# A change to a kernel

A Trainium2 kernel in raw Bass. Each change is traced through the code before it is run; then its result is given, and at the end why.

## The inputs

From the reference program:

~~~python
D_MODEL = 1024
BATCH = 1
SEQ = 512
DEPTH = 1
DEC_BATCH = 8
DEC_SEQ = 1
PAST_LEN = 1024
PAGE_SIZE = 128
MIX_WIDTH = D_MODEL
H_M = 4
MIX_M = MIX_WIDTH // 2
DH_M = MIX_M // H_M
H_A = 4
MIX_A = MIX_WIDTH - MIX_M
DH_A = MIX_A // H_A
H_IDX = 4
D_IDX = 64
TOPK_MAX = 256
N_MEM = 256
H_C = 4
DH_C = D_MODEL // H_C
D_FF = ((8 * D_MODEL // 3 + 127) // 128) * 128
CONV_W = 3
CHUNK = 128
Q_BLOCK = 128
ROPE_THETA = 10000.0
EPS = 1e-6
N_IN = 4 * MIX_M + 2 * H_M + 3 * MIX_A + H_IDX * D_IDX + D_IDX + H_IDX
kernel_name = 'hymba_mlstm_dsa_memxattn_convffn_step'
~~~

The reference program's inputs, by name, type and shape:

~~~text
x_prompt: float32 [1, 512, 1024]
x_sample: float32 [8, 1, 1024]
mem_prompt: float32 [1, 256, 1024]
cache_k: float32 [1, 80, 128, 4, 128]
cache_v: float32 [1, 80, 128, 4, 128]
cache_idx_k: float32 [1, 80, 128, 64]
cache_mem_k: float32 [1, 8, 256, 4, 256]
cache_mem_v: float32 [1, 8, 256, 4, 256]
state_mlstm_c: float32 [1, 8, 4, 128, 128]
state_mlstm_n: float32 [1, 8, 4, 128]
state_mlstm_m: float32 [1, 8, 4]
state_conv: float32 [1, 8, 2, 5632]
page_table: int32 [8, 8]
norm_mix: float32 [1, 1024]
w_in: float32 [1, 1024, 3916]
b_if: float32 [1, 8]
mlstm_norm: float32 [1, 512]
q_norm: float32 [1, 128]
k_norm: float32 [1, 128]
w_out: float32 [1, 1024, 1024]
norm_cross: float32 [1, 1024]
norm_mem: float32 [1, 1024]
w_cq: float32 [1, 1024, 1024]
w_ck: float32 [1, 1024, 1024]
w_cv: float32 [1, 1024, 1024]
w_co: float32 [1, 1024, 1024]
cq_norm: float32 [1, 256]
ck_norm: float32 [1, 256]
norm_ffn: float32 [1, 1024]
w_up: float32 [1, 1024, 5632]
conv_w: float32 [1, 3, 5632]
conv_b: float32 [1, 5632]
w_down: float32 [1, 2816, 1024]
~~~

## The kernel

This version passes the check below. Parts that the changes do not touch are left out, as marked.

~~~python
import numpy as np
from contextlib import ExitStack
import concourse.bass as bass
from concourse import mybir
F32 = mybir.dt.float32
F32R = mybir.dt.float32r
I32 = mybir.dt.int32
U32 = mybir.dt.uint32
ALU = mybir.AluOpType
ACT = mybir.ActivationFunctionType
AX = mybir.AxisListType.X
P = 128
D = 1024
KT = D // P
SEQ = 512
NTT = SEQ // P
B = 8
T = SEQ + B
# ... lines 19 to 25 left out
NFT = DFF // P
# ... lines 27 to 53 left out
def build(nc, A, O, last_stage=99):
    with ExitStack() as ctx:
# ... lines 56 to 69 left out
        ahi = sb("ahi", [P, KT, T], F32R)
        alo = sb("alo", [P, KT, T], F32R)
        ident = sb("ident", [P, P])
# ... lines 73 to 83 left out
        gains = sb("gains", [P, 82])
        cwrows = sb("cwrows", [2 * NFT, 3, P])
        cw = sb("cw", [P, 3, 2 * NFT])
# ... lines 87 to 90 left out
        epsc = sb("epsc", [P, 1])
# ... lines 92 to 95 left out
        G_MIX, G_CROSS, G_MEM, G_FFN, G_CQ, G_ML, G_CB = 0, 8, 16, 24, 32, 34, 38
        R0 = cursor[0]
        def reg(name, shape, at, dt=F32):
            return nc.alloc_sbuf_tensor_at(name, shape, dt, offset=R0 + 4 * at)
# ... lines 100 to 126 left out
        row_ss = tiny[:, 112:117]
        mem_in = reg("mem_in", [P, 2, D], 30048)
        mk_t = reg("mk_t", [P, 2, D], 16576)
        mv_t = reg("mv_t", [P, 2, D], 18656)
        kvT = reg("kvT", [P, 2, NMEM], 23904)
        hmhi = nc.alloc_sbuf_tensor_at("hmhi", [P, KT, NMEM], F32R, offset=ahi_at)
        hmlo = nc.alloc_sbuf_tensor_at("hmlo", [P, KT, NMEM], F32R, offset=ahi_at + 4 * KT * T)
        s_scr = reg("s_scr", [P, 4, 2, B, H], 7400)
        s_sum = reg("s_sum", [P, 4, 2, B], 7656)
        sg = reg("sg", [B * NPG, 2048], 30048)
        ikc = reg("ikc", [D_IDX, B * NPG, 32], 23904)
        x_in = reg("x_in", [P, NTT, D], 4160)
        xs_in = reg("xs_in", [B, D], 8320)
# ... lines 140 to 145 stand in the diff
        m_rot = reg("m_rot", [P, NTT, 3 * P], 8320)
        ms_rot = reg("ms_rot", [B, 3 * P], 9856)
        m_tmp = reg("m_tmp", [P, 2, 5 * D_IDX], 10240)
        iqT = reg("iqT", [P, 3, SEQ], 10880)
        PS = ctx.enter_context(nc.psum_tensor("PS", [P, 8, 512], F32))
        PJ = [PS[:, 0:2, :], PS[:, 2:4, :]]
        TA, TB, XA, XB = (PS[:, b, :] for b in (4, 5, 6, 7))
        consts_in, x_in_s = sem("consts_in"), sem("x_in_s")
        consts_made, vec_ready = sem("consts_made"), sem("vec_ready")
        raw_full = [sem("raw_full0"), sem("raw_full1")]
# ... lines 156 to 159 left out
        xT_turned, xT_ready, sq_ready, sq_used = sem("xT_turned"), sem("xT_ready"), sem("sq_ready"), sem("sq_used")
        rstd_ready, hs_ready, nhi_ready, nlo_ready = (
            sem("rstd_ready"), sem("hs_ready"), sem("nhi_ready"), sem("nlo_ready"))
        v_step, a_step = sem("v_step"), sem("a_step")
        bank_full = [sem(f"bank{b}_full") for b in range(4)]
        bank_read = [sem(f"bank{b}_read") for b in range(4)]
        BANKS = [TA, TB, XA, XB]
        filled, taken = [0] * 4, [0] * 4
        def pe_bank(pe, b):
            if filled[b]:
                pe.wait_ge(bank_read[b], filled[b])
            filled[b] += 1
            return BANKS[b]
        def rd_bank(eng, b):
            taken[b] += 1
            eng.wait_ge(bank_full[b], taken[b])
            return BANKS[b]
# ... lines 177 to 181 left out
        def S(ins, s=None):
            signal(nc.scalar, ins, a_step if s is None else s)
        def V(ins, s=None):
            signal(nc.vector, ins, v_step if s is None else s)
# ... lines 186 to 198 left out
        def pe_sumsq(pe, stage, k, squares, width):
            pe.wait_ge(sq_ready, KT * stage + k + 1)
# ... lines 201 to 206 left out
        def act_rstd(act, stage, out, width, n):
            act.wait_ge(sq_used, KT * (stage + 1))
            w = width // 2
            for half in range(2):
                S(nc.scalar.activation(out[:, half * w:(half + 1) * w], BANKS[half][:, 0:w], ACT.Ln, bias=epsc[:],
                                       scale=1.0 / n), bank_read[half])
            S(nc.scalar.activation(out[:, 0:width], out[:, 0:width], ACT.Exp, scale=-0.5), rstd_ready)
        def vec_norm(dve, stage, src, r, g0, h, width, lo=None):
            hi, lo = (ahi, alo) if lo is None else lo
            dve.wait_ge(rstd_ready, stage + 1)
            for k in range(KT + 1):
                if k < KT:
                    if KT * stage + k >= 2:
                        dve.wait_ge(nlo_ready, KT * stage + k - 1)
                    nc.vector.scalar_tensor_tensor(h[:, k % 2, 0:width], src[:, k, 0:width], gains[:, g0 + k:g0 + k + 1],
                                                   r[:, 0:width], ALU.mult, ALU.mult).then_inc(hs_ready, 1)
                if k:
                    dve.wait_ge(nhi_ready, KT * stage + k)
                    nc.vector.tensor_tensor(lo[:, k - 1, 0:width], h[:, (k - 1) % 2, 0:width],
                                            hi[:, k - 1, 0:width].bitcast(F32), ALU.subtract).then_inc(nlo_ready, 1)
# ... lines 227 to 250 left out
        def rope(x, t1, t2, out, cos, sin):
# ... lines 252 to 255 left out
            V(nc.vector.tensor_tensor(out[:, :, 0], t1[:, :, 0], t2[:, :, 0], ALU.subtract))
# ... lines 257 to 260 left out
        (misc_tok, gate_abs, gate_ln, iqT_ready, m_rot_ready, iwm_ready, rl_used, rl_ready, sg_full, ikc_full, s_scr_ready,
         s_sum_ready, srow_ready, halves_ready, rows_found, rt_ready, rs_ready, head_sq, head_ss, head_rstd,
         back_ready, sv_stored, stores, pidx_ready) = (sem(x) for x in (
             "misc_tok gate_abs gate_ln iqT_ready m_rot_ready iwm_ready rl_used rl_ready sg_full ikc_full s_scr_ready "
             "s_sum_ready srow_ready halves_ready rows_found rt_ready rs_ready head_sq head_ss head_rstd "
             "back_ready sv_stored stores pidx_ready").split())
        rt_stored = [sem("rt_stored0"), sem("rt_stored1")]
        heads_turned = sem("heads_turned")
        def pe_misc(pe):
# ... lines 270 to 272 left out
            for tt in range(NTT + 1):
                w = P if tt < NTT else B
                bank = pe_bank(pe, tt % 2)
                for f, rows in ((0, P), (1, P), (2, r)):
                    m = nc.tensor.transpose(bank[0:w, f * P:f * P + rows], z_i[0:rows, f, tt * P:tt * P + w],
                                            ident[0:rows, 0:rows])
                m.then_inc(bank_full[tt % 2], 1)
        def pe_idx_back(pe):
            pe.wait_ge(m_rot_ready, NTT + 1)
            for f in range(3):
                bank = pe_bank(pe, f % 2)
                for tt in range(NTT):
                    m = nc.tensor.transpose(bank[:, tt * P:(tt + 1) * P], m_rot[:, tt, f * P:(f + 1) * P], ident[:])
                m.then_inc(bank_full[f % 2], 1)
            bank = pe_bank(pe, 1)
            for h in range(H):
                m = nc.tensor.transpose(bank[0:D_IDX, h * B:(h + 1) * B], ms_rot[:, h * D_IDX:(h + 1) * D_IDX],
                                        ident[0:B, 0:B])
            m.then_inc(bank_full[1], 1)
            pe.wait_ge(iwm_ready, 1)
            m = nc.tensor.matmul(pe_bank(pe, 0)[:, 0:B * H], ones[0:B, :], tiny[0:B, 64:96], start=True, stop=True)
            m.then_inc(bank_full[0], 1)
        def pe_idx_score(pe, qt):
            pe.wait_ge(iqT_ready, 3)
            n = (qt + 1) * P
            for h in range(H):
                r = D_IDX * (h % 2)
                nc.tensor.matmul(pe_bank(pe, h % 2)[:, 0:n], iqT[r:r + D_IDX, h // 2, qt * P:(qt + 1) * P],
                                 iqT[r:r + D_IDX, 2, 0:n], start=True, stop=True).then_inc(bank_full[h % 2], 1)
        def pe_gather(pe, c):
            pe.wait_ge(sg_full, 16 * (c + 1))
            for g in range(4):
                bank = pe_bank(pe, g % 2)
                for r in range(8):
                    m = nc.tensor.transpose(bank[0:D_IDX, r * D_IDX:(r + 1) * D_IDX],
                                            sg[:, (g * 8 + r) * D_IDX:(g * 8 + r + 1) * D_IDX], ident[0:B * NPG, 0:B * NPG])
                m.then_inc(bank_full[g % 2], 1)
# ... lines 310 to 317 left out
            m.then_inc(bank_full[0], 1)
        def pe_sidx(pe):
            pe.wait_ge(s_sum_ready, 1)
            bank = pe_bank(pe, 0)
            for c in range(4):
                m = nc.tensor.transpose(bank[0:2 * B, c * P:(c + 1) * P], s_sum[:, c].rearrange("p g b -> p (g b)"), ident[:])
            m.then_inc(bank_full[0], 1)
            nc.tensor.matmul(pe_bank(pe, 1)[0:2 * B, 0:1], own[:, 0:2, :].rearrange("r h b -> r (h b)"), tiny[0:B, 41:42],
                             start=True, stop=True).then_inc(bank_full[1], 1)
        def pe_turn(pe, name):
# ... lines 328 to 330 left out
            if name[:2] != "mq":
                bank = pe_bank(pe, 0)
                for tt in range(NTT):
                    m = nc.tensor.transpose(bank[:, tt * P:(tt + 1) * P], z[:, tt * P:(tt + 1) * P], ident[:])
                m.then_inc(bank_full[0], 1)
            if name[:2] != "mv":
                i = 0 if name[:2] == "mk" else 1
                nc.tensor.transpose(pe_bank(pe, i)[0:B, 0:P], z[:, SEQ:T], ident[:]).then_inc(bank_full[i], 1)
        def pe_back(pe, g, h):
# ... lines 340 to 342 left out
            for tt in range(NTT):
                m = nc.tensor.transpose(bank[:, tt * P:(tt + 1) * P], rt[:, j % 2, tt, :], ident[:])
            m.then_inc(bank_full[0], 1)
        def pe_back_s(pe, g):
# ... lines 347 to 349 left out
            for h in range(H):
                m = nc.tensor.transpose(bank[:, h * B:(h + 1) * B], src[:, h * DH:(h + 1) * DH], ident[0:B, 0:B])
            m.then_inc(bank_full[1], 1)
        def act_misc(act):
            for tt in range(NTT + 1):
                bank = rd_bank(act, tt % 2)
                dst, w = (m_tok[:, tt, :], P) if tt < NTT else (ms_tok[:], B)
                S(nc.scalar.copy(dst, bank[0:w, 0:N_MISC]), bank_read[tt % 2])
            act.sem_inc(misc_tok, 1)
        def act_gates(act):
            act.wait_ge(gate_abs, 1)
            S(nc.scalar.activation(tiny[:, 0:20], tiny[:, 0:20], ACT.Exp))
            S(nc.scalar.activation(tiny[:, 0:20], tiny[:, 0:20], ACT.Ln, bias=ones[:, 0:1]), gate_ln)
        def act_idx_back(act):
            for f in range(3):
                bank = rd_bank(act, f % 2)
                S(nc.scalar.copy(iqT[:, f, :], bank[:]), bank_read[f % 2])
                act.sem_inc(iqT_ready, 1)
# ... lines 368 to 372 left out
        def act_idx_score(act, qt):
            n = (qt + 1) * P
            for h in range(H):
# ... lines 376 to 380 left out
                act.sem_inc(rl_ready, 1)
        def act_gather(act, c):
            for g in range(4):
# ... lines 384 to 386 left out
                act.sem_inc(ikc_full, 1)
            S(nc.scalar.activation(s_scr[:, c].rearrange("p g b h -> p (g b h)"), rd_bank(act, 0)[:, 0:2 * B * H],
                                   ACT.Relu), bank_read[0])
            act.sem_inc(s_scr_ready, 1)
        def act_sidx(act):
# ... lines 392 to 397 left out
            act.sem_inc(srow_ready, 1)
        def act_rms_small(act, x, n, sem_in, k, sem_out):
            act.wait_ge(sem_in, k)
            S(nc.scalar.activation(x, x, ACT.Ln, bias=epsc[0:x.shape[0]], scale=1.0 / n))
            S(nc.scalar.activation(x, x, ACT.Exp, scale=-0.5), sem_out)
        def act_turn(act, name):
# ... lines 404 to 422 left out
            if g in ("aq", "ak"):
                act.sem_inc(heads_turned, 1)
# ... lines 425 to 430 left out
        def act_back(act, g, h):
# ... lines 432 to 434 left out
            act.sem_inc(back_ready, 1)
# ... lines 436 to 443 left out
        def vec_misc(dve):
# ... lines 445 to 447 left out
            for tt in range(NTT + 1):
                prompt = tt < NTT
                x, rot, w = (m_tok[:, tt], m_rot[:, tt], P) if prompt else (ms_tok[:], ms_rot[:], B)
                tab = rope_i[:, tt] if prompt else rope_is[:]
                cos, sin = (tab[:, a].unsqueeze(1).to_broadcast([w, 5, D_IDX // 2]) for a in range(2))
# ... lines 453 to 455 left out
                if prompt:
                    V(v.tensor_copy(iw_tok[:, tt], x[:, ROT:ROT + H]))
                V(v.tensor_tensor(gt[0:w, tt], x[:, ROT + H:N_MISC], bif[0:w], ALU.add))
# ... lines 459 to 461 left out
            V(v.tensor_tensor(tiny[0:B, 64:96].rearrange("r (b h) -> r b h", b=B), own[:].rearrange("r h b -> r b h"),
                              ms_tok[:, ROT:ROT + H].unsqueeze(1).to_broadcast([B, B, H]), ALU.mult), iwm_ready)
        def vec_gates(dve):
            f = gt[:, :, H:2 * H]
            dve.wait_ge(gate_ln, 1)
            V(nc.vector.scalar_tensor_tensor(f, f, 0.0, tiny[:, 0:20].rearrange("p (t h) -> p t h", h=H), ALU.min,
                                             ALU.subtract))
        def vec_new_score(dve):
            v = nc.vector
            t = rw[0:B, 2].rearrange("b t d -> b (t d)")[:, 0:256]
            V(v.tensor_tensor(t.rearrange("b (h d) -> b h d", h=H), ms_rot[:, 0:256].rearrange("b (h d) -> b h d", h=H),
                              ms_rot[:, 256:320].unsqueeze(1).to_broadcast([B, H, D_IDX]), ALU.mult))
# ... lines 474 to 522 left out
        def pe_sidx_merge(pe):
            pe.wait_ge(halves_ready, 1)
            nc.tensor.matmul(pe_bank(pe, 2)[0:B, 0:2 * TOPK_S], ident[0:2 * B, B:2 * B],
                             svals[:].rearrange("b a k -> b (a k)"), start=True, stop=True).then_inc(bank_full[2], 1)
# ... lines 527 to 661 left out
        def pool_hooks(pool, n):
            c = {2: 0, 8: 1, 10: 2, 12: 3}.get(n)
            if c is not None:
                if c == 0:
                    pool.wait_ge(pidx_ready, 1)
# ... lines 667 to 687 left out
        SEL = [None, (0, 2), (2, 5), (5, 9)]
# ... lines 689 to 697 left out
        def pool_weights(pool, t):
            s = t % 2
            pool.wait_ge(hi_full[s], mem_base(t) + 1)
            nc.gpsimd.tensor_tensor(wlo[:, s], raw[:, s], whi[:, s].bitcast(F32), ALU.subtract).then_inc(split_full[s], 1)
# ... lines 702 to 769 left out
        def pe_att(pe, i):
            if 0 <= i - 1 < N_ATT:
# ... lines 772 to 776 left out
                m.then_inc(bank_full[0], 1)
            if i < N_ATT:
# ... lines 779 to 781 left out
                nc.tensor.matmul(pe_bank(pe, 2 + i % 2)[:, 0:(qt + 1) * P], z_a[:, h, qt * P:(qt + 1) * P],
                                 z_a[:, H + h, 0:(qt + 1) * P], start=True, stop=True).then_inc(bank_full[2 + i % 2], 1)
# ... lines 784 to 792 left out
        def act_att(act, i):
            if 0 <= i - 1 < N_ATT:
# ... lines 795 to 800 left out
                act.sem_inc(p_turned, 1)
# ... lines 802 to 810 left out
        def vec_att(dve, i):
# ... lines 812 to 818 left out
            if i < N_ATT:
# ... lines 820 to 824 left out
                bias = negm[:] if qt == 0 else selb[:, SEL[qt][0]:SEL[qt][1], :].rearrange("p a b -> p (a b)")
# ... lines 826 to 832 left out
        sp = reg("sp_row", [HB, 2 * P + 1], 24544)[:]
        def pe_satt_rows(pe):
# ... lines 835 to 840 left out
            m.then_inc(bank_full[2], 1)
# ... lines 842 to 880 left out
        def vec_satt_k(dve, b):
# ... lines 882 to 885 left out
            dve.sem_inc(k_used, 2)
        def vec_satt_sum(dve, b):
# ... lines 888 to 891 left out
            dve.sem_inc(sx_a, 1)
        def pe_satt_soft(pe):
# ... lines 894 to 898 left out
            nc.tensor.matmul(bank[0:HB, 2 * P:2 * P + 1], own[:].rearrange("r h b -> r (h b)"), tiny[0:B, 40:41],
                             start=False, stop=True).then_inc(bank_full[2], 1)
        def pe_satt_turn(pe):
# ... lines 902 to 905 left out
            nc.tensor.matmul(bank[:, 2 * HB:3 * HB], aw[0:HB, 1, 0:P], ident[0:HB, 0:HB], start=True,
                             stop=True).then_inc(bank_full[3], 1)
# ... lines 908 to 910 left out
        def vec_satt_soft(dve):
# ... lines 912 to 920 left out
            dve.sem_inc(spT_ready, 1)
# ... lines 922 to 937 left out
        def act_satt_v(act):
            act.wait_ge(v_used, B)
            S(nc.scalar.copy(S64[:, 0:HB], BANKS[1][:, 0:HB]), bank_read[1])
            act.sem_inc(satt_act, 1)
# ... lines 942 to 961 left out
        def pe_ml_prep(pe):
# ... lines 963 to 967 left out
            m.then_inc(bank_full[2], 1)
            pe.wait_ge(ab_ready, 1)
            for i in range(2):
# ... lines 971 to 973 left out
                m.then_inc(bank_full[0], 1)
        def act_ml_prep(act):
            for i in range(2):
                S(nc.scalar.copy(rows[:, i], rd_bank(act, 0)[0:H, :]), bank_read[0])
            act.sem_inc(arow_ready, 1)
# ... lines 979 to 987 left out
        def pe_ml_rows(pe, h):
            pe.wait_ge(mrow_ready, 1)
            for i, r in enumerate((2, 1)):
                nc.tensor.matmul(pe_bank(pe, i)[:], rowsel[0:H, h, :], rows[:, r], start=True,
                                 stop=True).then_inc(bank_full[i], 1)
# ... lines 993 to 1001 left out
        def pe_ml_score(pe, h, st):
            n = SEQ - st * P
            nc.tensor.matmul(pe_bank(pe, 2 + st % 2)[:, 0:n], z_m[:, H + h, st * P:(st + 1) * P],
                             z_m[:, h, st * P:SEQ], start=True, stop=True).then_inc(bank_full[2 + st % 2], 1)
# ... lines 1006 to 1015 left out
        def pe_ml(pe, h):
# ... lines 1017 to 1032 left out
            m.then_inc(bank_full[0], 1)
# ... lines 1034 to 1037 left out
            m.then_inc(bank_full[1], 1)
# ... lines 1039 to 1042 left out
            nc.tensor.matmul(pe_bank(pe, 0)[:], ones[:], hsq[:], start=True, stop=True).then_inc(bank_full[0], 1)
        def act_ml_m(act):
            S(nc.scalar.copy(mb[:], rd_bank(act, 0)[:]), bank_read[0])
            act.sem_inc(mb_ready, 1)
        def act_ml_em(act):
            S(nc.scalar.activation(em[:], rd_bank(act, 1)[:], ACT.Exp, scale=-1.0), bank_read[1])
            act.sem_inc(em_ready, 1)
        def act_ml(act, h):
# ... lines 1051 to 1057 left out
            for st in range(NTT):
# ... lines 1059 to 1061 left out
                bias = ab[:, 0, st, h:h + 1]
# ... lines 1063 to 1065 left out
                act.sem_inc(dd_ready, 1)
# ... lines 1067 to 1093 left out
        def vec_ml(dve, h):
# ... lines 1095 to 1097 left out
            for st in range(NTT):
# ... lines 1099 to 1102 left out
                dve.sem_inc(wd_ready, 1)
# ... lines 1104 to 1150 left out
        def pe_mls(pe):
            pe.wait_ge(qm_ready, 1)
            nc.tensor.matmul(pe_bank(pe, 2)[:, 0:4 * HB], ones[0:B, :], qm[:].rearrange("r q h b -> r (q h b)"),
                             start=True, stop=True).then_inc(bank_full[2], 1)
            for b in range(B):
                for i in range(2):
                    nc.tensor.matmul(pe_bank(pe, 2 + i)[:], rowsel[:, b, :], s_tok[:, 1 + i, :], start=True,
                                     stop=True).then_inc(bank_full[2 + i], 1)
# ... lines 1159 to 1163 left out
            nc.tensor.matmul(pe_bank(pe, 0)[:, 0:HB], ones[:], sx[:, 1], start=True, stop=True).then_inc(bank_full[0], 1)
# ... lines 1165 to 1245 left out
        def vec_key_norm(dve):
# ... lines 1247 to 1251 left out
            dve.sem_inc(mk_ready, 1)
# ... lines 1253 to 1285 left out
        def act_mixers(act):
# ... lines 1287 to 1311 left out
            act.sem_inc(mix_stored, 1)
# ... lines 1313 to 1320 left out
        def vec_mixers(dve):
# ... lines 1322 to 1339 left out
            dve.sem_inc(ya_ready, 1)
# ... lines 1341 to 1401 left out
        def sp_stream(sp, stage, start=0):
# ... lines 1403 to 1418 left out
        def pool_split(pool, i):
            for s in range(2):
                pool.wait_ge(hi_full[s], i + (BASE["ck"][s] + 1))
                nc.gpsimd.tensor_tensor(wlo[:, s], raw[:, s], whi[:, s].bitcast(F32), ALU.subtract).then_inc(split_full[s], 1)
        def act_squares(act, stage, f):
            act.wait_ge(out_free[f % 2], BASE["out"][f % 2] + f // 2 + 1)
            act.wait_ge(sq_used, KT * stage + f - 1 if f >= 2 else KT * stage)
            nc.scalar.activation(sq2[:, f % 2], xT[:, f], ACT.Square).then_inc(sq_ready, 1)
# ... lines 1427 to 1436 left out
        def pe_out_tile(pe, i, s):
            pe.wait_ge(split_full[s], BASE["out"][s] + i + 1)
            pe.wait_ge(out_free[s], BASE["out"][s] + i)
            pe_product(s, PJ[s], P, KT, ahi, alo).then_inc(w_used[s], 1)
# ... lines 1441 to 1456 left out
        def act_out_proj(act):
# ... lines 1458 to 1469 left out
            for k in range(KT):
                act.wait_ge(hs_ready, KT + k + 1)
                nc.scalar.copy(ahi[:, k], hs8[:, k]).then_inc(nhi_ready, 1)
# ... lines 1473 to 1487 left out
        def vec_cross_norm(dve):
            v = nc.vector
            dve.wait_ge(rstd_ready, 2)
            for k in range(KT):
                v.scalar_tensor_tensor(hs8[:, k], xT[:, k], gains[:, G_CROSS + k:G_CROSS + k + 1], rstd2[:], ALU.mult,
                                       ALU.mult).then_inc(hs_ready, 1)
            for k in range(KT):
                dve.wait_ge(nhi_ready, KT + k + 1)
                v.tensor_tensor(alo[:, k], hs8[:, k], ahi[:, k].bitcast(F32), ALU.subtract).then_inc(nlo_ready, 1)
        def pe_pair(pe, stage, i, between=None):
            base = BASE[stage]
            for s in range(2):
                pe.wait_ge(split_full[s], i + (base[s] + 1))
                pe.wait_ge(out_free[s], i + base[s])
                pe_product(s, PJ[s], P, KT, ahi, alo).then_inc(w_used[s], 1)
# ... lines 1503 to 1517 left out
        def act_norm(act, stage, src, width, hi):
            for k in range(KT):
                act.wait_ge(sq_used, KT * stage + k - 1 if k >= 2 else KT * stage)
                nc.scalar.activation(sq2[:, k % 2, 0:width], src[:, k, 0:width], ACT.Square).then_inc(sq_ready, 1)
            act_rstd(act, stage, rstd2, width, D)
            for k in range(KT):
                act.wait_ge(hs_ready, KT * stage + k + 1)
                nc.scalar.copy(hi[:, k, 0:width], hs2[:, k % 2, 0:width]).then_inc(nhi_ready, 1)
        def pe_turn_in(pe, k0, k1):
            pe.wait_ge(x_in_s, 16 * (NTT + 1) + 16 * 6)
            if k0 == 0:
# ... lines 1529 to 1531 left out
                m.then_inc(bank_full[2], 1)
            for k in range(k0, k1):
# ... lines 1534 to 1536 left out
                m.then_inc(bank_full[3 - k % 2], 1)
# ... lines 1538 to 1544 left out
        def vec_mem_keys(dve, f0, f1):
            v = nc.vector
            for f in range(f0, f1):
                V(v.tensor_scalar(mkT[:, f], rd_bank(dve, 2 + f % 2)[:, 0:NMEM], gains[:, G_CQ + f % 2:G_CQ + f % 2 + 1], SCALE_C,
                                  ALU.mult, ALU.mult), bank_read[2 + f % 2])
                dve.sem_inc(kn_ready, 1)
        def pe_mem_keys(pe, f0, f1):
            pe.wait_ge(mk_ready, 1)
            for f in range(f0, f1):
# ... lines 1554 to 1556 left out
                m.then_inc(bank_full[2 + f % 2], 1)
# ... lines 1558 to 1639 left out
        def pe_sumsq_prompt(pe, f):
            pe.wait_ge(sq_ready, 2 * KT + f + 1)
# ... lines 1642 to 1686 left out
        def pe_fused(pe):
# ... lines 1688 to 1693 left out
            for n in range(2, KT):
# ... lines 1695 to 1699 left out
                pe_product(s, PJ[s], P, KT, ahi, alo).then_inc(w_used[s], 1)
# ... lines 1701 to 1734 left out
        def act_query_rstd(act, h):
# ... lines 1736 to 1740 left out
            act.sem_inc(rq_ready, 1)
        def act_cross_exp(act, p):
# ... lines 1743 to 1745 left out
            for i in range(2):
                nc.scalar.activation(px[:, i], XA[:, i * NMEM:(i + 1) * NMEM], ACT.Exp, bias=xpair(1)[:, i:i + 1],
                                     scale=rq[:, q0 + i, h:h + 1], accum_out=xpair(2)[:, i:i + 1]).then_inc(xa_exp, 1)
        def act_cross_scale(act, p):
            act.wait_ge(xa_rec, p + 1)
            for i in range(2):
                nc.scalar.activation(px[:, i], px[:, i], ACT.Identity, scale=xpair(3)[:, i:i + 1]).then_inc(xa_p, 1)
# ... lines 1753 to 1777 left out
        def act_square_prompt(act, f):
            act.wait_ge(out_free[f % 2], BASE["co"][f % 2] + f // 2 + 1)
            act.wait_ge(sq_used, 2 * KT + f - 1 if f >= 2 else 2 * KT)
            nc.scalar.activation(sq2[:, f % 2, 0:SEQ], xT[:, f, 0:SEQ], ACT.Square).then_inc(sq_ready, 1)
        def act_fused(act):
# ... lines 1783 to 1822 left out
            for k in range(KT):
                act.wait_ge(hs_ready, 2 * KT + k + 1)
                nc.scalar.copy(ahi[:, k, 0:SEQ], hs2[:, k % 2, 0:SEQ]).then_inc(nhi_ready, 1)
# ... lines 1826 to 1854 left out
        def vec_sample_rows(dve, i):
# ... lines 1856 to 1860 left out
            dve.sem_inc(ta_read, 1)
        def vec_key_rows(dve, table, n):
            for use in table.get(n, []):
# ... lines 1864 to 1869 left out
                nc.vector.tensor_tensor(k, k, bank.unsqueeze(1).to_broadcast([P, 2, SEQ]), ALU.mult).then_inc(ta_read, 1)
# ... lines 1871 to 1975 left out
        def pool_split_tile(pool, j):
            s = j % 2
            pool.wait_ge(hi_full[s], BASE["co"][s] + j // 2 + 1)
            nc.gpsimd.tensor_tensor(wlo[:, s], raw[:, s], whi[:, s].bitcast(F32), ALU.subtract).then_inc(split_full[s], 1)
        def pool_key(pool, m):
# ... lines 1981 to 1984 left out
            nc.gpsimd.tensor_tensor(k[:], k[:], qb[:, m % 2].unsqueeze(1).to_broadcast([P, 2, D]), ALU.mult).then_inc(kq_ready, 1)
# ... lines 1986 to 1989 left out
        def pe_sample_soft(pe):
            pe.wait_ge(xs_scored, B)
            bank = ta_use(pe, "soft")
            for t in range(2):
                m = nc.tensor.transpose(bank[0:HB, t * P:(t + 1) * P], xS[:, t].rearrange("p h b -> p (h b)"), ident[:])
            m.then_inc(ta_full, 1)
        def pe_sample_turn(pe):
            pe.wait_ge(so_dve, SO_P)
            bank = ta_use(pe, "turn")
            for t in range(2):
                m = nc.tensor.transpose(bank[:, t * HB:(t + 1) * HB], xp[:, t * P:(t + 1) * P], ident[0:HB, 0:HB])
            m.then_inc(ta_full, 1)
        def vec_sample_soft(dve):
            v = nc.vector
            V(v.tensor_copy(xp[:], ta_got(dve, "soft")[0:HB, 0:NMEM]))
            dve.sem_inc(ta_read, 1)
            V(v.tensor_reduce(xc[0:HB, 8:9], xp[:], AX, ALU.max))
            V(v.tensor_scalar(xc[0:HB, 9:10], xc[0:HB, 8:9], -SCALE_C, None, ALU.mult))
            dve.sem_inc(so_dve, 1)
# ... lines 2009 to 2012 left out
            dve.sem_inc(so_dve, 1)
        def vec_sample_turn(dve):
# ... lines 2015 to 2018 left out
            dve.sem_inc(ta_read, 1)
            dve.sem_inc(so_dve, 1)
        def act_sample_soft(act):
            act.wait_ge(so_dve, SO_MAX)
            S(nc.scalar.activation(xp[:], xp[:], ACT.Exp, bias=xc[0:HB, 9:10], scale=SCALE_C, accum_out=xc[0:HB, 10:11]))
            act.sem_inc(so_act, 1)
# ... lines 2025 to 2035 left out
        def act_sample_v(act):
            act.wait_ge(xs_used, B)
            S(nc.scalar.copy(xO[:], TB))
            act.sem_inc(so_act, 1)
        def pe_sample_out(pe):
            pe.wait_ge(so_act, SO_VALUES)
            for c in range(4):
                m = nc.tensor.transpose(XB[:, c * P:(c + 1) * P], xO[:, c * P:(c + 1) * P], ident[:])
            m.then_inc(so_pe, 1)
        def vec_sample_out(dve):
# ... lines 2046 to 2053 left out
            dve.sem_inc(so_dve, 1)
# ... lines 2055 to 2063 left out
        def pe_sample_norm(pe):
            pe.wait_ge(so_act, SO_ROWS)
            for k in range(KT):
                m = nc.tensor.transpose(TA[:, k * B:(k + 1) * B], co_row[:, k * P:(k + 1) * P], ident[0:B, 0:B])
# ... lines 2068 to 2072 left out
        def act_sample_co(act):
# ... lines 2074 to 2077 left out
            act.sem_inc(so_act, 1)
# ... lines 2079 to 2081 left out
            S(a.activation(rstdS[:], TB[:, 0:B], ACT.Ln, bias=epsc[:], scale=1.0 / D))
            a.activation(rstdS[:], rstdS[:], ACT.Exp, scale=-0.5).then_inc(so_act, 1)
            act.wait_ge(so_dve, SO_SCALED)
            a.copy(ahi[:, :, SEQ:T], hS[:]).then_inc(so_act, 1)
        def vec_sample_co(dve):
# ... lines 2087 to 2091 left out
            V(v.tensor_tensor(hS[:], x, rstdS[:].unsqueeze(1).to_broadcast([P, KT, B]), ALU.mult))
            v.tensor_tensor(hS[:], hS[:], gains[:, G_FFN:G_FFN + KT].unsqueeze(2).to_broadcast([P, KT, B]),
                            ALU.mult).then_inc(so_dve, 1)
            dve.wait_ge(so_act, SO_HI)
            v.tensor_tensor(alo[:, :, SEQ:T], hS[:], ahi[:, :, SEQ:T].bitcast(F32), ALU.subtract).then_inc(so_dve, 1)
        def pe_hist(pe):
            pe.wait_ge(hist_in, 16)
            pe.wait_ge(rstd_ready, 3)
            for i in range(2):
                bank = pe_bank(pe, 2 + i)
                for f in range(NFT):
                    m = nc.tensor.transpose(bank[:, f * 2 * B:(f + 1) * 2 * B],
                                            hist_rows[:, (i * NFT + f) * P:(i * NFT + f + 1) * P], ident[0:2 * B, 0:2 * B])
                m.then_inc(bank_full[2 + i], 1)
        def taps(j):
            return cw[:, j].unsqueeze(2).to_broadcast([P, 2 * NFT, B])
        def vec_hist(dve):
# ... lines 2109 to 2115 left out
            V(v.tensor_tensor(hconv[:], hconv[:], gains[:, G_CB:G_CB + 2 * NFT].unsqueeze(2).to_broadcast([P, 2 * NFT, B]),
# ... lines 2117 to 2119 left out
            dve.sem_inc(so_dve, 1)
# ... lines 2121 to 2123 left out
        def act_up(act):
# ... lines 2125 to 2133 left out
            for i in range(NFT):
                r = i % 2
                for s in range(2):
# ... lines 2137 to 2145 left out
                    a.activation(c_bank(s, r)[:], ub[:, s, r, 2:2 + SEQ], ACT.Identity, bias=gains[:, G_CB + f:G_CB + f + 1],
                                 scale=cw[:, 2, f:f + 1]).then_inc(c_made, 1)
# ... lines 2148 to 2157 left out
        def vec_up(dve):
            v = nc.vector
            def conv(i, s):
# ... lines 2161 to 2164 left out
                V(v.scalar_tensor_tensor(c, ub[:, s, r, 1:1 + SEQ], cw[:, 1, f:f + 1], c, ALU.mult, ALU.add))
                V(v.scalar_tensor_tensor(c, ub[:, s, r, 0:SEQ], cw[:, 0, f:f + 1], c, ALU.mult, ALU.add), u_free)
            def low(i):
                dve.wait_ge(hi_made, i + 1)
                v.tensor_tensor(gLo[:, i, 0:SEQ], c_bank(1, i % 2)[:], gHi[:, i, 0:SEQ].bitcast(F32),
                                ALU.subtract).then_inc(g_lo, 1)
            def sample_conv(i0, i1):
# ... lines 2172 to 2176 left out
                dve.sem_inc(so_dve, 1)
            def sample_out(k, i0, i1):
# ... lines 2179 to 2182 left out
                V(v.tensor_tensor(gLo[:, i0:i1, SEQ:T], g, gHi[:, i0:i1, SEQ:T].bitcast(F32), ALU.subtract), gs_lo)
# ... lines 2184 to 2197 left out
        def pe_last(pe):
            for i in range(2 * NFT // 4):
                bank = pe_bank(pe, i % 2)
                for f in range(4):
                    m = nc.tensor.transpose(bank[0:2 + B, f * P:(f + 1) * P], ulast[:, 4 * i + f, :], ident[:])
                m.then_inc(bank_full[i % 2], 1)
# ... lines 2204 to 2240 left out
        def pe_out(pe):
            for o in range(2):
                pe.wait_ge(out_free[o], BASE["down"][o] + KT // 2)
            for k in range(KT):
                bank = pe_bank(pe, k % 2)
                for tt in range(NTT):
                    m = nc.tensor.transpose(bank[:, tt * P:(tt + 1) * P], xT[:, k, tt * P:(tt + 1) * P], ident[:])
                m.then_inc(bank_full[k % 2], 1)
            for i in range(2):
                bank = pe_bank(pe, 2 + i)
                for k in range(4):
                    m = nc.tensor.transpose(bank[0:B, k * P:(k + 1) * P], xT[:, 4 * i + k, SEQ:T], ident[:])
                m.then_inc(bank_full[2 + i], 1)
# ... lines 2254 to 2264 left out
        def vec_out(dve):
            for i in range(2):
                V(nc.vector.tensor_copy(ys_tok[:, i * SEQ:(i + 1) * SEQ], rd_bank(dve, 2 + i)[0:B, :]), bank_read[2 + i])
            dve.sem_inc(so_dve, 1)
# ... lines 2269 to 2329 left out
        def in_area(k):
            return (PJ[1][:, 0, :], PJ[1][:, 1, :], TB, XA)[k % 4]
        block = ctx.enter_context(nc.Block())
        @block.sync
        def _(sp):
            for t in range(NTT):
                sp.dma_start(x_in[:, t, :], A["x_prompt"][0, t * P:(t + 1) * P, :]).then_inc(x_in_s, 16)
            sp.dma_start(xs_in[:], A["x_sample"][:, 0, :]).then_inc(x_in_s, 16)
            w_in = A["w_in"][0].rearrange("(k p) c -> p k c", p=P)
            for n, (name, col) in enumerate(IN_TILES):
                s, u = uses(n)
# ... lines 2341 to 2346 stand in the diff
                    sp.wait_ge(consts_in, 16 * 20)
                    sp.sem_inc(raw_full[s], 16)
                else:
                    sp.dma_start(raw[:, s], w_in[:, :, col:col + P]).then_inc(raw_full[s], 16)
            sync_tail(sp)
        @block.gpsimd
        def _(pool):
            g = nc.gpsimd
            made = [0]
            def made_by(ins):
                made[0] += 1
                ins.then_inc(consts_made, 1)
                pool.wait_ge(consts_made, made[0])
            for t, v in ((ident, 0.0), (ones, 1.0), (tri, 1.0), (negm, 0.0), (posm, 0.0), (rowsel, 1.0), (own, 1.0),
                         (gt, 0.0), (epsc, EPS)):
                made_by(g.memset(t[:], v))
            made_by(g.affine_select(out=ident[:], in_=ident[:], compare_op=ALU.not_equal, fill=1.0, base=0,
# ... lines 2364 to 2374 left out
            for n in range(N_IN):
# ... lines 2376 to 2378 left out
                g.tensor_tensor(wlo[:, s, :, 0:w], raw[:, s, :, 0:w], whi[:, s, :, 0:w].bitcast(F32),
                                ALU.subtract).then_inc(split_full[s], 1)
# ... lines 2381 to 2383 left out
        def _(act):
            a = nc.scalar
            a.preload_act_table_set("natural_log_exp_and_others")
            for dst, src in (
# ... lines 2388 to 2391 left out
                    (vecs[G_MIX:G_MIX + 8], A["norm_mix"].rearrange("o (a b) -> (o a) b", b=P)),
# ... lines 2393 to 2399 left out
                    (qg[:], A["q_norm"].to_broadcast([P, DH])),
                    (kg[:], A["k_norm"].to_broadcast([P, DH])),
                    (ckg[:], A["ck_norm"].to_broadcast([P, 2 * DH])),
                    (ptw[:], A["page_table"].rearrange("b (g o) -> (b g) o", o=1)),
                    (ptr[:], A["page_table"]),
                    (bif[:], A["b_if"].to_broadcast([P, 2 * H]))):
                act.dma_start(dst, src).then_inc(consts_in, 16)
            def split_hi(n):
                s, u = uses(n)
                w = D_IDX + 3 * H if n == 2 else P
                act.wait_ge(raw_full[s], 16 * (u + 1))
                if u:
                    act.wait_ge(w_used[s], u)
                a.copy(whi[:, s, :, 0:w], raw[:, s, :, 0:w]).then_inc(hi_full[s], 1)
# ... lines 2414 to 2439 stand in the diff
                    act_hooks(act, n, q)
                act.wait_ge(w_used[s], u + 1)
                dst, rows = (z_i[:, n], P) if n < 3 else (z_a[:, n - 3], P) if n < 15 else (z_m[:, n - 15], P)
                if n == 2:
                    dst, rows = z_i[0:D_IDX + 3 * H, 2], D_IDX + 3 * H
                if n + 2 < N_IN:
                    split_hi(n + 2)
                a.copy(dst.rearrange("p (a b) -> p a b", a=2), PJ[s][0:rows, :, 0:HALF]).then_inc(out_free[s], 1)
                act_hooks(act, n, 3)
            act_tail(act)
        @block.vector
        def _(dve):
            v = nc.vector
            dve.wait_ge(x_in_s, 16 * (NTT + 1))
# ... lines 2454 to 2478 stand in the diff
            vec_tail(dve)
        @block.tensor
        def _(pe):
            t = nc.tensor
            pe.wait_ge(consts_made, 15)
            pe.wait_ge(consts_in, 16 * 18)
            t.transpose(pe_bank(pe, 0)[:, 0:82], vecs[:], ident[0:82, 0:82])
            bank = TA
# ... lines 2487 to 2505 stand in the diff
            pe.sem_inc(sq_used, KT)
            for k in range(NTT, KT):
                pe.wait_ge(nlo_ready, k + 1)
                m = pe_product(0, PJ[0], P, KT, ahi, alo, ks=range(k, k + 1))
            m.then_inc(w_used[0], 1)
            for q in range(4):
                pe_hooks(pe, 0, q)
            for n in range(1, N_IN):
                s, u = uses(n)
                m = P if n != 2 else D_IDX + 3 * H
# ... lines 2516 to 2518 left out
                for q in range(4):
                    ins = pe_product(s, PJ[s], m, KT, ahi, alo, ks=range(2 * q, 2 * q + 2))
# ... lines 2521 to 2524 left out
_OUT_SHAPES = [(1, SEQ, D), (B, 1, D), (1, 1, SEQ, H, DH), (1, 1, SEQ, H, DH), (1, 1, SEQ, D_IDX),
# ... lines 2526 to 2545 left out
~~~

## The check

Each version is built for the chip and then run in the instruction-level simulator with its race detector on. The run must end, and the outputs must be finite and agree with the reference within bounds. A version can fail by a data race, a semaphore race, a deadlock, NaN or inf, wrong values, a read of memory that it has not written, or a refusal by the build. The simulator fills memory that was never written with NaN and refuses most reads of bytes that still belong to an earlier tile. The race detector takes semaphore waits and drains, with what follows from them, as order. Queue order serves between TensorE's matmuls and transposes, except in the row-tile case below; on another engine it does not order a compute instruction's write after an earlier compute instruction's read, whatever the distance. It also counts as data races, when nothing orders them, two engines on one PSUM bank and 32-partition quadrant, reads included; two matmuls from different row tiles of one tiling mode into one bank and quadrant; and two Pool instructions in which different Q7 cores both read or both write the same 16 partitions, the cores being counted from each operand's start partition. A wait on an engine's compute instruction covers its earlier compute instructions. Most reads of SBUF or PSUM bytes last written under another tensor's name are refused, padding included.

## Change 1, to the kernel above

~~~diff
--- before.py
+++ after.py
@@ -140,6 +140,8 @@
         sq_junk = reg("sq_junk", [P, D], 12416)
         dv_junk = reg("dv_junk", [P, D], 13456)
         xs_n = reg("xs_n", [P, KT, B], 14496)
+        r_diag = reg("r_diag", [P, NTT, P], 14560)
+        r_diag_s = reg("r_diag_s", [B, B], 15072)
         z_i = reg("z_i", [P, 3, T], 4160)
         m_tok = reg("m_tok", [P, NTT, N_MISC], 5720)
         ms_tok = reg("ms_tok", [B, N_MISC], 7048)
@@ -2341,6 +2343,8 @@
                 if u:
                     sp.wait_ge(split_full[s], u)
                 if name == "ikw":
+                    sp.wait_ge(vec_ready, 1)
+                    sp.wait_ge(pidx_ready, 1)
                     w = C_IQ + H * D_IDX
                     sp.dma_start(raw[:, s, :, 0:D_IDX + H], w_in[:, :, w:w + D_IDX + H]).then_inc(consts_in, 16)
                     sp.dma_start(raw[:, s, :, D_IDX + H:D_IDX + 3 * H], w_in[:, :, C_G:C_G + 2 * H]).then_inc(consts_in, 16)
@@ -2414,26 +2418,27 @@
             act.wait_ge(x_in_s, 16 * (NTT + 1))
             for tt in range(2):
                 S(a.activation(sq_junk[:], x_in[:, tt], ACT.Square, accum_out=row_ss[:, tt:tt + 1]))
+            act.wait_ge(sq_ready, KT)
+            act.wait_ge(consts_made, 15)
+            S(a.activation(row_ss[:, 0:NTT], row_ss[:, 0:NTT], ACT.Ln, bias=epsc[:], scale=1.0 / D))
+            S(a.activation(row_ss[:, 0:NTT], row_ss[:, 0:NTT], ACT.Exp, scale=-0.5), rstd_ready)
             S(a.activation(sq_junk[0:B], xs_in[:], ACT.Square, accum_out=row_ss[0:B, NTT:NTT + 1]))
+            S(a.activation(row_ss[0:B, NTT:NTT + 1], row_ss[0:B, NTT:NTT + 1], ACT.Ln, bias=epsc[0:B], scale=1.0 / D))
+            S(a.activation(row_ss[0:B, NTT:NTT + 1], row_ss[0:B, NTT:NTT + 1], ACT.Exp, scale=-0.5), xT_ready)
+            split_hi(0)
             bank = rd_bank(act, 0)
             S(a.copy(gains[:], bank[:, 0:82]), vec_ready)
-            S(a.copy(cw[:], bank[:, 128:260].rearrange("p (j f) -> p j f", j=3)), bank_read[0])
-            S(a.activation(row_ss[0:B, NTT:NTT + 1], row_ss[0:B, NTT:NTT + 1], ACT.Ln, bias=epsc[0:B], scale=1.0 / D))
-            S(a.activation(row_ss[0:B, NTT:NTT + 1], row_ss[0:B, NTT:NTT + 1], ACT.Exp, scale=-0.5))
-            act.wait_ge(sq_ready, KT)
-            S(a.activation(row_ss[:, 0:NTT], row_ss[:, 0:NTT], ACT.Ln, bias=epsc[:], scale=1.0 / D))
-            S(a.activation(row_ss[:, 0:NTT], row_ss[:, 0:NTT], ACT.Exp, scale=-0.5), rstd_ready)
-            for x, r in ((x_in[:, 0], row_ss[:, 0:1]), (x_in[:, 1], row_ss[:, 1:2]), (xs_in[:], row_ss[0:B, NTT:NTT + 1])):
-                S(a.activation(x, x, ACT.Identity, scale=r), xT_ready)
-            split_hi(0)
-            act.wait_ge(hs_ready, 3)
-            S(a.copy(ahi[:, :, SEQ:T], xs_n[:]), xT_ready)
             for k in range(KT):
                 act.wait_ge(xT_turned, k + 1)
                 a.activation(ahi[:, k, 0:SEQ], in_area(k), ACT.Identity, scale=gains[:, G_MIX + k:G_MIX + k + 1]).then_inc(
                     nhi_ready, 1)
+                if k == 2:
+                    act.wait_ge(hs_ready, 3)
+                    S(a.copy(ahi[:, :, SEQ:T], xs_n[:]), xT_ready)
                 if k == 3:
                     split_hi(1)
+                if k == 5:
+                    S(a.copy(cw[:], bank[:, 128:260].rearrange("p (j f) -> p j f", j=3)), bank_read[0])
             for n, (name, _) in enumerate(IN_TILES):
                 s, u = uses(n)
                 for q in range(3):
@@ -2454,25 +2459,32 @@
             for tt in range(2, NTT):
                 V(v.tensor_tensor_reduce(dv_junk[:], x_in[:, tt], x_in[:, tt], 1.0, 0.0, ALU.mult, ALU.add, row_ss[:, tt:tt + 1]))
             dve.sem_inc(sq_ready, KT)
+            dve.wait_ge(consts_made, 15)
+            dve.wait_ge(rstd_ready, 1)
+            for tt in range(NTT - 1):
+                V(v.tensor_scalar(r_diag[:, tt], ident[:], row_ss[:, tt:tt + 1], None, ALU.mult))
+            V(v.tensor_scalar(r_diag[:, NTT - 1], ident[:], row_ss[:, NTT - 1:NTT], None, ALU.mult), hs_ready)
+            dve.wait_ge(xT_ready, 1)
+            V(v.tensor_scalar(r_diag_s[:], ident[0:B, 0:B], row_ss[0:B, NTT:NTT + 1], None, ALU.mult), hs_ready)
             dve.wait_ge(consts_in, 16 * 18)
             ptf = tiny[0:B * NPG, 104:109]
             V(v.tensor_copy(ptf[:, 4:5], ptw[:]))
             for c in range(4):
                 V(v.tensor_scalar(ptf[:, c:c + 1], ptf[:, 4:5], 4.0, float(c), ALU.mult, ALU.add))
             V(v.tensor_copy(pidx[:], ptf[:, 0:4]), pidx_ready)
-            dve.wait_ge(rstd_ready, 1)
-            for tt in range(2, NTT):
-                V(v.tensor_scalar(x_in[:, tt], x_in[:, tt], row_ss[:, tt:tt + 1], None, ALU.mult), hs_ready)
-            dve.wait_ge(vec_ready, 1)
-            V(v.tensor_tensor(xs_n[:], rd_bank(dve, 3)[:, 0:KT * B].rearrange("p (k b) -> p k b", k=KT),
-                              gains[:, G_MIX:G_MIX + KT].unsqueeze(2).to_broadcast([P, KT, B]), ALU.mult), bank_read[3])
-            dve.sem_inc(hs_ready, KT - 2)
-            dve.wait_ge(xT_ready, 4)
-            V(v.tensor_tensor(alo[:, :, SEQ:T], xs_n[:], ahi[:, :, SEQ:T].bitcast(F32), ALU.subtract))
             for k in range(KT):
                 dve.wait_ge(nhi_ready, k + 1)
                 v.scalar_tensor_tensor(alo[:, k, 0:SEQ], in_area(k), gains[:, G_MIX + k:G_MIX + k + 1],
                                        ahi[:, k, 0:SEQ].bitcast(F32), ALU.mult, ALU.subtract).then_inc(nlo_ready, 1)
+                if k == 1:
+                    dve.wait_ge(vec_ready, 1)
+                    V(v.tensor_tensor(xs_n[:], rd_bank(dve, 3)[:, 0:KT * B].rearrange("p (k b) -> p k b", k=KT),
+                                      gains[:, G_MIX:G_MIX + KT].unsqueeze(2).to_broadcast([P, KT, B]), ALU.mult), bank_read[3])
+                    dve.sem_inc(hs_ready, 1)
+                if k == 2:
+                    dve.wait_ge(xT_ready, 2)
+                    V(v.tensor_tensor(alo[:, :, SEQ:T], xs_n[:], ahi[:, :, SEQ:T].bitcast(F32), ALU.subtract), hs_ready)
+                    dve.sem_inc(hs_ready, KT - 4)
             for n in range(N_IN):
                 for q in range(4):
                     vec_hooks(dve, n, q)
@@ -2487,19 +2499,23 @@
             for j in range(3):
                 m = t.transpose(bank[:, 128 + j * 44:128 + (j + 1) * 44], cwrows[:, j, :], ident[0:44, 0:44])
             m.then_inc(bank_full[0], 1)
-            pe.wait_ge(xT_ready, 3)
-            bank = pe_bank(pe, 3)
-            for k in range(KT):
-                m = t.transpose(bank[:, k * B:(k + 1) * B], xs_in[:, k * P:(k + 1) * P], ident[0:B, 0:B])
-            m.then_inc(bank_full[3], 1)
-            pe.wait_ge(hs_ready, 2)
+            pe.wait_ge(hs_ready, 1)
             for k in range(KT):
                 if k >= NTT:
                     pe.wait_ge(nlo_ready, k - NTT + 1)
                 for tt in range(NTT):
-                    m = t.transpose(in_area(k)[:, tt * P:(tt + 1) * P], x_in[:, tt, k * P:(k + 1) * P], ident[:])
+                    m = t.matmul(in_area(k)[:, tt * P:(tt + 1) * P], x_in[:, tt, k * P:(k + 1) * P], r_diag[:, tt],
+                                 start=True, stop=True)
                 m.then_inc(xT_turned, 1)
+                if k == 1:
+                    pe.wait_ge(hs_ready, 2)
+                    bank = pe_bank(pe, 3)
+                    for kk in range(KT):
+                        m = t.matmul(bank[:, kk * B:(kk + 1) * B], xs_in[:, kk * P:(kk + 1) * P], r_diag_s[:], start=True,
+                                     stop=True)
+                    m.then_inc(bank_full[3], 1)
                 if k == NTT:
+                    pe.wait_ge(hs_ready, 4)
                     pe.wait_ge(split_full[0], 1)
                 if k >= NTT:
                     pe_product(0, PJ[0], P, KT, ahi, alo, ks=range(k - NTT, k - NTT + 1))
~~~

### Trace

1. Hunks, in order.
- Two regions appear: `r_diag` at word 14560 (4*128 = 512 words) and `r_diag_s` at 15072 (8 words).
- SP waits on `vec_ready` and `pidx_ready` before the ikw DMAs.
- ACT: the `Ln`/`Exp` on `row_ss` and `split_hi(0)` move earlier. The in-place scaling of `x_in`/`xs_in` goes. The sample copy into `ahi` moves to k == 2 and `cw` to k == 5. `xT_ready` totals 2, not 4.
- DVE: diagonals are built from `ident`. `xs_n` moves to k == 1 and the sample part of `alo` to k == 2. `hs_ready` steps change.
- PE: transposes become matmuls with the diagonals. Waits on `hs_ready` are 1, 2 and 4.

2. Space. `dv_junk` ends at 13456+1024 = 14480 and `xs_n` at 14496+64 = 14560. `r_diag` ends at 15072 and `r_diag_s` at 15080. The next printed region is `mk_t` at 16576. Regions of lines 100 to 126 are left out; no printed one overlaps.

3. Matmul. `lhsT = x_in[:, tt, k*P:(k+1)*P]` is [token, feature] and `r_diag[:, tt]` is diagonal, so out[f, t] = x[t, f]*r[t], as before. The Trainium skill gives a matmul as `lhsT.T @ rhs`. The sample form has K = 8, out [128, 8]. Each matmul is `start=True, stop=True` on its own columns; clearing the bank's bits harms none, since nothing accumulates there. All operands start at partition 0, so there are no row tiles. Legal.

4. First reads of the diagonals. `r_diag` reads `ident` after `consts_made` 15 and `row_ss` after `rstd_ready` 1. ACT reaches that after `sq_ready` KT, so DVE's columns 2 and 3 are present. `r_diag_s` waits for `xT_ready` 1, signalled by the last `Exp` on column 4. PE waits for `hs_ready` 1, which implies DVE's wait on `x_in_s`, so `x_in` and `xs_in` are loaded.

5. Is `consts_in` raced? PE and DVE wait for 16*18 while SP adds 16 twice. `vec_ready` follows PE's transposes, so PE's wait is past. `pidx_ready` follows DVE's wait. Both printed 18-waits precede the increments.

6. Deadlock, by hand. PE k = 0 needs `hs_ready` 1; k = 1 then needs 2. ACT gives `xT_ready` 1 before it waits on bank 0, so DVE reaches 2. ACT k = 0, 1 gives `nhi_ready` 2. DVE k = 1 reads bank 3 and raises `hs_ready` to 3. ACT k = 2 then copies the sample columns and gives `xT_ready` 2. DVE k = 2 proceeds. PE k = 4 waits for `nlo_ready` 1, `hs_ready` 4 and `split_full[0]` 1. SP blocks only at n = 2, after the first two tiles were issued. No cycle.

7. PSUM. `in_area` is banks 2, 3, 5, 6; TA is 4, XB is 7, `PJ[0]` is 0 and 1. DVE reads `in_area(k)` after `nhi_ready` k+1, so ACT has finished. PE rewrites it at k+4 after `nlo_ready` k+1. TA is held until `cw` signals `bank_read[0]`, and XB until `bank_read[3]`. No conflict.

8. `hs_ready` by count: `r_diag[:, 3]` gives 1, `r_diag_s` gives 2, `sem_inc(hs_ready, 1)` gives 3, `V(alo..., hs_ready)` gives 4, `sem_inc(hs_ready, KT - 4)` gives 8 = KT. The later base KT is kept. But can 4 be reached without the `alo` write? The instruction's increment fires on completion, whereas `sem_inc` runs on the sequencer. The Trainium skill says the sequencer waits only for earlier instructions to be dispatched, so an increment there can fire while the instruction is in flight.

9. That rests on what `V` waits for. `signal` stands in lines 177 to 181, left out. The printed lines narrow it: `v_step` and `a_step` exist for calls with no semaphore named, which points to a wait on the semaphore just incremented, at a count kept per semaphore; a drain would not need them. In the printed code every semaphore that mixes kinds of increment, such as `so_dve`, `so_act` and `ta_read`, takes `V(...)` and then `sem_inc`, never `V(..., so_dve)`. Before the change `hs_ready` had its two `V` calls ahead of any `sem_inc`, so a count of `V` calls agreed with the value.

10. With such a count, the new sequence runs: `V` calls 1 and 2 wait for 1 and 2, correctly. `sem_inc(hs_ready, 1)` lifts the value to 3 outside the count. The third call, on `alo[:, :, SEQ:T]`, waits for 3, already met. DVE's sequencer goes on to `sem_inc(hs_ready, KT - 4)` with the subtraction in flight: 3+4 = 7. PE's `pe.wait_ge(hs_ready, 4)` may then be met by that increment instead of the one from `alo`.

11. Does another wait cover `alo`'s sample columns? PE at k = 4 also waits for `nlo_ready` 1, sent at DVE k = 0, before the subtraction. At k = 5 and 6 it needs 2 and 3, both still earlier. Only `nlo_ready` 4, waited for at k = 7, lies behind it. `split_full[0]` is Pool's. `pe_product` with ks = 0 reads all T columns, so nothing else closes it. The `ahi` half is safe, as DVE waited for `xT_ready` 2 first.

12. Remaining places. `xs_n` is signalled on `bank_read[3]`, which has no printed untracked increments, so its `sem_inc` follows completion. `gains` is signalled on `vec_ready` before ACT uses it as scale. `z_i` overwrites `x_in` only after `w_used[0]`, behind all PE reads. `cw` is needed only by later convolution stages. No printed line waits on `xT_ready` above 2.

13. Weighing. Data flow, banks and cycles hold up. The weak place is `hs_ready` 4: if `V` waits on its own per-semaphore count, two different increments can meet PE's wait, with a data race on `alo` behind it. If `V` drains, the version passes. The printed usage favours the first, so the forecast is a semaphore race, held with limited confidence.

Verdict before the run: it fails with a semaphore race (chance of passing: 42 in 100).

### Result

The version failed with a semaphore race.

~~~text
SemaphoreRace: PE (I-5565) waits for semaphore $119 hs_ready >= 4, which can be met by DVE (I-3174) (incremented it to 3), DVE (I-3178) (incremented it to 4) and also by DVE (I-3174) (incremented it to 3), DVE (I-3180) (incremented it to 8): on hardware the wait may pass after either.
~~~

## Trying a fix

Steps 9 and 10 found this fault. DVE I-3174 is `sem_inc(hs_ready, 1)`, to 3; I-3178 is the `alo` subtract, to 4; I-3180 is `sem_inc(hs_ready, KT - 4)`, to 8. PE's wait for 4 needs one increment that follows the completed subtract.

~~~diff
--- before.py
+++ after.py
@@ -2484,6 +2484,6 @@
                 if k == 2:
                     dve.wait_ge(xT_ready, 2)
-                    V(v.tensor_tensor(alo[:, :, SEQ:T], xs_n[:], ahi[:, :, SEQ:T].bitcast(F32), ALU.subtract), hs_ready)
-                    dve.sem_inc(hs_ready, KT - 4)
+                    V(v.tensor_tensor(alo[:, :, SEQ:T], xs_n[:], ahi[:, :, SEQ:T].bitcast(F32), ALU.subtract))
+                    dve.sem_inc(hs_ready, KT - 3)
             for n in range(N_IN):
                 for q in range(4):
~~~

`V` on `v_step` likely waits for the subtract, as the kernel before the change relied on. Then one `sem_inc` lifts `hs_ready` from 3 to 8, so only it meets PE's wait for 4, with `alo` complete. The total stays 2+1+5 = 8 = KT, and no wait moves, so no deadlock appears. What remains is a hidden second fault, such as a left-out region over `r_diag` or a left-out wait on `xT_ready`. Chance of passing: 86 in 100.

The patched version passed the check.

The run confirms that one `sem_inc` behind the `alo` subtract meets PE's wait and that the later counts still agree; the patched version was not run on a chip. The patch cures the fault: `v_step` carries the subtract's completion, as `sq_ready` already relies on. It gives up only the subtract's own `hs_ready` increment, and keeps every part of the change. "No wait moves" leaves out the wait inside `V`, which now holds DVE until the subtract is complete; that wait closes no cycle. No other printed place needs the mend.

## Why change 1 failed

For a wait for at least a count, an uncounted increment that can meet the wait in place of a counted one is safe only when it is ordered after the wait or after the increments that the wait counted. The big `sem_inc` was ordered after neither.

Before change 1 PE waited on `hs_ready` only for the two `V` calls, which came ahead of any `sem_inc` on it. The sample columns of `alo` were written before every `nlo_ready` increment, so PE's waits on `nlo_ready` covered them. Moving the subtract to k == 2 took that cover away.

A chip would be exposed too. The Trainium skill's PSUM page says that sequencer instructions wait only for earlier ones to be dispatched, so the increment can overtake the write and PE can read unfinished sample columns of `alo` (not run).

The trace in hindsight. The forecast before the first run was right, and by the right cause; steps 8 to 11 decided it.

Step 9 is too broad: every mixed semaphore "takes `V(...)` and then `sem_inc`". `so_dve`, `so_act` and `ta_read` also take a plain `.then_inc(..., 1)`. Step 6's "SP blocks only at n = 2" is false: `if u:` makes SP wait at every tile with `u` of 1 or more.

The failing run settles that `V` on `hs_ready` did not order the `sem_inc` behind the subtraction. The patched version shows that `V` on `v_step` does, which speaks against a plain drain and for a count per semaphore; `signal` itself stays unseen. Step 11's reading of `pe_product` rests on left-out lines.

To carry over. When a bare `sem_inc` and a helper's tracked increments come to alternate on one semaphore, recompute each wait with every later increment that is ordered neither after the wait nor after the increments that it counted landing before an unfinished instruction's own.
